# A change to a kernel

A Trainium2 kernel in Tile. Each change is traced through the code before it is run; then its result is given, and at the end why.

## The inputs

From the reference program:

~~~python
D_MODEL = 1024
BATCH = 1
SEQ = 1024
DEPTH = 1
DEC_BATCH = 1
DEC_SEQ = 32
PAST_LEN = 256
CHUNK = 64
GLA_HEADS = 4
GLA_DK = 64
GLA_DV = 128
GLA_LR = 16
GLA_GATE_TAU = 16.0
GDN_HEADS = 4
GDN_DK = 128
GDN_DV = 128
CONV_W = 4
GLA_QK = GLA_HEADS * GLA_DK
GLA_V = GLA_HEADS * GLA_DV
GDN_QK = GDN_HEADS * GDN_DK
GDN_V = GDN_HEADS * GDN_DV
GDN_QKV = 2 * GDN_QK + GDN_V
D_MIX = GLA_V + GDN_V
IN_SIZES = (GLA_QK, GLA_QK, GLA_V, GLA_LR, GLA_V, GDN_QKV, GDN_HEADS, GDN_HEADS, GDN_V)
N_IN = GLA_QK * 2 + GLA_V * 2 + GLA_LR + GDN_QKV + 2 * GDN_HEADS + GDN_V
PEER_HEADS = 8
PEER_QDIM = 256
PEER_HALF = PEER_QDIM // 2
N_KEYS = 128
N_EXPERTS = N_KEYS * N_KEYS
PEER_TOPK = 16
PEER_BLOCK = 256
NORM_EPS = 1e-6
kernel_name = "hymba_gla_gdn_peer_stream_step"
_drawn_inputs = setup_inputs
def setup_inputs(seed: int = 0) -> dict:
    key = jax.random.key(seed)
    ks = jax.random.split(key, 24)
    f32 = jnp.float32
    nrm = lambda k, shape, scale: jax.random.normal(k, shape, f32) * scale
    dt = jnp.exp(jax.random.uniform(ks[12], (DEPTH, GDN_HEADS), f32, math.log(1e-3), math.log(1e-1)))
    return {
        "x_prompt": nrm(ks[0], (BATCH, SEQ, D_MODEL), 1.0),
        "x_sample": nrm(ks[1], (DEC_BATCH, DEC_SEQ, D_MODEL), 1.0),
        "state_gla": nrm(ks[2], (DEPTH, DEC_BATCH, GLA_HEADS, GLA_DK, GLA_DV), 0.1),
        "state_gdn": nrm(ks[3], (DEPTH, DEC_BATCH, GDN_HEADS, GDN_DK, GDN_DV), 0.1),
        "state_gdn_conv": nrm(ks[4], (DEPTH, DEC_BATCH, CONV_W - 1, GDN_QKV), 1.0),
        "norm_mix_w": 1.0 + nrm(ks[5], (DEPTH, D_MODEL), 0.02),
        "w_in": nrm(ks[6], (DEPTH, D_MODEL, N_IN), D_MODEL ** -0.5),
        "gla_w_gk2": nrm(ks[7], (DEPTH, GLA_LR, GLA_QK), GLA_LR ** -0.5),
        "gla_b_gk": nrm(ks[8], (DEPTH, GLA_QK), 0.1),
        "gla_norm_w": 1.0 + nrm(ks[9], (DEPTH, GLA_DV), 0.02),
        "gdn_conv_w": nrm(ks[10], (DEPTH, CONV_W, GDN_QKV), CONV_W ** -0.5),
        "gdn_a_log": jnp.log(jax.random.uniform(ks[11], (DEPTH, GDN_HEADS), f32, 1.0, 16.0)),
        "gdn_dt_bias": jnp.log(jnp.expm1(dt)),
        "gdn_norm_w": 1.0 + nrm(ks[13], (DEPTH, GDN_DV), 0.02),
        "w_out": nrm(ks[14], (DEPTH, D_MIX, D_MODEL), D_MIX ** -0.5),
        "norm_ffn_w": 1.0 + nrm(ks[15], (DEPTH, D_MODEL), 0.02),
        "peer_wq": nrm(ks[16], (DEPTH, D_MODEL, PEER_HEADS * PEER_QDIM), D_MODEL ** -0.5),
        "peer_k1": nrm(ks[17], (DEPTH, PEER_HEADS, N_KEYS, PEER_HALF), PEER_HALF ** -0.5),
        "peer_k2": nrm(ks[18], (DEPTH, PEER_HEADS, N_KEYS, PEER_HALF), PEER_HALF ** -0.5),
        "peer_u": nrm(ks[19], (DEPTH, N_EXPERTS, D_MODEL), D_MODEL ** -0.5),
        "peer_v": nrm(ks[20], (DEPTH, N_EXPERTS, D_MODEL), D_MODEL ** -0.5),
        "norm_final_w": 1.0 + nrm(ks[21], (D_MODEL,), 0.02),
    }
def setup_inputs(seed=0):
    import zlib
    import numpy as np
    out = dict(_drawn_inputs(seed))
    spreads = {}
    factors = {'gla_norm_w': 6.87,
     'gdn_norm_w': 7.304,
     'norm_ffn_w': 8.0,
     'peer_wq': 4.343,
     'peer_k1': 4.385,
     'peer_k2': 4.439,
     'peer_u': 4.698,
     'peer_v': 4.214,
     'norm_final_w': 2.745}
    for name, (base, spread) in spreads.items():
        noise = np.random.default_rng([zlib.crc32(name.encode()), seed]).standard_normal(out[name].shape)
        drawn = base * np.exp(spread * noise) if base else spread * noise
        out[name] = __import__('jax').numpy.asarray(drawn.astype(out[name].dtype))
    for name, factor in factors.items():
        out[name] = (out[name] * factor).astype(out[name].dtype)
    return out
~~~

## The kernel

This version passes the check below. Parts that the changes do not touch are left out, as marked.

~~~python
# ... lines 1 to 4 stand in the diff
from concourse import mybir
from concourse._compat import with_exitstack
from concourse.masks import make_identity
F32 = mybir.dt.float32
F32R = mybir.dt.float32r
I32 = mybir.dt.int32
U32 = mybir.dt.uint32
U8 = mybir.dt.uint8
# ... lines 13 to 17 left out
P = 128
D = 1024
KB = D // P
SEQ = 1024
DEC = 32
NT = SEQ // P
NTOK = SEQ + DEC
TILES = list(range(NT)) + ["S"]
# ... lines 26 to 28 left out
NCAND = 50
LENS = [16, 8, 5, 4, 3, 2, 2, 2]
OFFS = [0, 16, 24, 29, 33, 36, 38, 40, 42, 43, 44, 45, 46, 47, 48, 49]
PROJ = [[0, 1, "S"], [2, 3, 4], [5, 6, 7]]
GROUPS = [[0], [1, "S"], [2, 3], [4, 5], [6, 7]]
# ... lines 34 to 46 stand in the diff
@with_exitstack
def layer_kernel(ctx: ExitStack, tc: tile.TileContext, A: dict):
    nc = tc.nc
    mm = nc.tensor.matmul
    const = ctx.enter_context(tc.tile_pool(name="const", bufs=1))
    dram = ctx.enter_context(tc.tile_pool(name="dram", bufs=1, space=bass.MemoryType.DRAM))
    psum = ctx.enter_context(tc.tile_pool(name="psum", bufs=1, space=bass.MemoryType.PSUM))
    gs = ctx.enter_context(tc.tile_pool(name="gs", bufs=1, side="right"))
    rctx = ExitStack()
    rt = rctx.enter_context(tc.tile_pool(name="rt", bufs=1))
    mctx = ExitStack()
    mc = mctx.enter_context(tc.tile_pool(name="mc", bufs=1))
    mx = mctx.enter_context(tc.tile_pool(name="mx", bufs=1))
    nbank = [0]
    def bank(name, stream=None):
        if stream is None:
            nbank[0] += 1
            stream = ("rt", "gla", "rt", "gla", "gdA", "gdB")[nbank[0] % 6]
        return psum.tile([P, 512], F32, name=name, tag=stream, bufs=1 if stream in ("gdA", "gdB") else 2)
# ... lines 66 to 92 left out
    def ntok(t):
        return DEC if t == "S" else P
    xres, h2d, xdram = {}, {}, {}
    h2Td = dram.tile([P, KB, len(DENSE) * P], F32, name="h2Td")
    where, d_sm, d_qk, d_cv, d_tm = {}, [], [], [], []
    for g, ts in enumerate(PROJ):
        for i, t in enumerate(ts):
            where[t] = g, i
        n = i * P + ntok(t)
        d_sm.append(dram.tile([64, n], F32, name=f"d_sm{g}"))
        d_qk.append(dram.tile([P, 4, n], F32, name=f"d_qk{g}"))
        d_cv.append(dram.tile([P, 12, n], F32, name=f"d_cv{g}"))
        d_tm.append(dram.tile([3, n, 512], F32, name=f"d_tm{g}"))
# ... lines 106 to 119 left out
    def transpose_rows(dst, off, src, n, halves=(0, 1), stream=None):
        for half in halves:
            p = bank("ptr", stream)
            for j in range(4):
                b = (half * 4 + j if len(halves) == 2 else j) * P
                nc.tensor.transpose(p[:, j * P:j * P + n], src[:n, b:b + P],
                                    ident[:n, :n])
            nc.scalar.copy(dst[:, half * 4:half * 4 + 4, off:off + n],
                           p.rearrange("p (j t) -> p j t", j=4)[:, :, :n])
# ... lines 129 to 139 left out
    for g, ts in enumerate(PROJ):
        aA.append(mc.tile([P, len(ts), 4], F32, name=f"aA{g}"))
        egA.append(mc.tile([P, len(ts), 12], F32, name=f"egA{g}"))
        nrA.append(mc.tile([P, len(ts), 20], F32, name=f"nrA{g}"))
# ... lines 144 to 147 left out
    def frame_gates(g, p1, smT, dtb, nexa):
        ni = len(PROJ[g])
        a, eg = aA[g], egA[g]
# ... lines 151 to 154 left out
        for i0, i1, n in pieces(g):
# ... lines 156 to 162 left out
        e = p1.tile(S3, F32, name="ge")
# ... lines 164 to 180 left out
    def frame_norms(g, p1, ss, ib):
        ni = len(PROJ[g])
        nr = nrA[g]
        for i0, i1, n in pieces(g):
# ... lines 185 to 194 left out
    pk = {}
    def project(g):
        tiles = PROJ[g]
        ni = len(tiles)
        N = (ni - 1) * P + ntok(tiles[-1])
        first, last = g == 0, g == len(PROJ) - 1
        sample = tiles[-1] == "S"
# ... lines 202 to 222 left out
        for i, t in enumerate(tiles):
# ... lines 224 to 230 left out
            for half in range(2):
# ... lines 232 to 235 left out
                ks = slice(half * 4, half * 4 + 4)
# ... lines 237 to 247 left out
        def row_tile():
            return p1.tile([P, 3 * P], F32, name="row", bufs=2)
        if first:
            cw = pk["cw"] = p1.tile([P, 12, 4], F32, name="cw")
            nc.scalar.dma_start(cw, A["convw"])
            pk["gw"] = p1.tile([P, 2, P], F32, name="gw")
# ... lines 254 to 256 left out
            pk["hist"] = p1.tile([P, 12, 3], F32, name="hist")
            nc.vector.memset(pk["hist"], 0.0)
            pk["tails"] = p1.tile([P, 12, 3], F32, name="tails")
# ... lines 260 to 274 left out
        for u in range(16):
# ... lines 276 to 285 left out
            ci = p1.tile([P, 3 * P + 3], F32, name="ci", bufs=1)
# ... lines 287 to 299 left out
            if b < 8:
                sq = p1.tile([P, 3 * P], F32, name="sq", bufs=1)
                nc.scalar.activation(sq[:, :L], row[:, :L], AF.Square)
                pn = bank("pn", "rt")
                for i, t in enumerate(tiles):
                    n, o = ntok(t), i * P + (3 if t == "S" else 0)
                    mm(pn[:n, i:i + 1], sq[:, o:o + n], ones[:, 0:1], start=True, stop=True)
                for i0, i1, n in pieces(g):
                    nc.scalar.copy(ss[:n, i0:i1, b], pn[:n, i0:i1])
            if b == 7:
                frame_norms(g, p1, ss, ib)
            nc.scalar.dma_start(d_cv[g][:, b, 0:nf], row[:, 0:nf])
            if sample:
                nc.scalar.dma_start(d_cv[g][:, b, nf:], row[:, nf + 3:L])
            yield None
        for u in range(6):
            c, hf = divmod(u, 2)
            acc = [pbank("ptm") for _ in range((ni + 1) // 2)]
            ps = [acc[i // 2][:, (i % 2) * 256:(i % 2) * 256 + 256] for i in range(ni)]
            for kh in range(4):
                w = chunk(A["win_t"][u, kh])
                for i, t in enumerate(tiles):
                    n = ntok(t)
                    for k in range(2):
                        kb = kh * 2 + k
                        mm3(ps[i][:n], (hh[:, kb, i * P:i * P + n], hl[:, kb, i * P:i * P + n]), (w[0][:, k], w[1][:, k]),
                            kb == 0 and i % 2 == 0, kb == KB - 1, skip_group_check=True)
                yield None
            for i, t in enumerate(tiles):
                n = ntok(t)
                o = p1.tile([P, 256], F32, name="o", bufs=2)
# ... lines 331 to 334 left out
                    o3 = o[:n].rearrange("p (h e) -> p h e", h=2)
                    nc.vector.tensor_tensor(o3, o3, bc(gw[:n, c - 1, None, :], [n, 2, P]), op=ALU.mult)
                nc.scalar.dma_start(d_tm[g][c, i * P:i * P + n, hf * 256:(hf + 1) * 256], o[:n])
            yield None
        if sample:
# ... lines 340 to 365 stand in the diff
            nc.sync.dma_start(xres[t][:ntok(t)], A["xs"] if t == "S" else A["xp"][t * P:(t + 1) * P, :])
        for half in range(8):
            w = rt.tile([P, KB, P], F32, name="wch", tag="wqb", bufs=4)
            nc.sync.dma_start(w, A["wout"][half])
            for t in tiles:
                n = ntok(t)
                p = bank("pwo", "rt")
                for kb in range(KB):
# ... lines 374 to 379 stand in the diff
            nc.scalar.dma_start(xdram[t], xres[t][:n])
    def route(tiles):
        offs = {}
        N = 0
        for t in tiles:
            offs[t] = N
            N += ntok(t)
        h2T = rt.tile([P, KB, N], F32, name="h2T", bufs=1)
        nffn = rt.tile([P, D], F32, name="nffn", tag="wqb", bufs=4)
        nc.scalar.dma_start(nffn, bass.AP(tensor=A["nffn"].tensor, offset=A["nffn"].offset, ap=[[0, P], [1, D]]))
        for t in tiles:
            n = ntok(t)
# ... lines 392 to 394 left out
            transpose_rows(h2T, offs[t], h2, n, stream="rt")
            if t in DENSE:
                i = DENSE.index(t)
# ... lines 398 to 401 left out
        vt = {t: rt.tile([P, 16, 16], F32, name="vt", bufs=2) for t in tiles}
        it = {t: rt.tile([P, 16, 16], U16, name="it", bufs=2) for t in tiles}
        for b in range(16):
            w = rt.tile([P, KB + 1, P], F32, name="wqb", tag="wqb", bufs=4)
            nc.sync.dma_start(w, A["wq"][b])
            p = bank("pq", "rt")
            for kb in range(KB):
                mm(p[:, :N], w[:, kb, :], h2T[:, kb, :], start=(kb == 0), stop=(kb == KB - 1))
            qb = rt.tile([P, N], F32, name="qb", bufs=2)
            nc.scalar.copy(qb, p[:, :N])
            ps = bank("psc", "rt")
            for i, t in enumerate(tiles):
                n = ntok(t)
                mm(ps[:n, i * P:(i + 1) * P], qb[:, offs[t]:offs[t] + n], w[:, KB, :], start=True, stop=True)
            for i, t in enumerate(tiles):
                n = ntok(t)
                sc = rt.tile([P, P], F32, name="sc", bufs=2)
                nc.scalar.copy(sc[:n], ps[:n, i * P:(i + 1) * P])
                sc2 = rt.tile([P, P], F32, name="sc2", bufs=2)
                nc.vector.max(vt[t][:n, b, 0:8], sc[:n])
                nc.vector.max_index(it[t][:n, b, 0:8], vt[t][:n, b, 0:8], sc[:n])
# ... lines 423 to 486 stand in the diff
                mm(pa[h % 2][:n, c * w:(c + 1) * w], kh[r:r + 64, c, :], qh[r:r + 64, c, :], start=True, stop=True)
            for h in range(4):
                src = pa[h % 2][:n, (h // 2) * w:(h // 2 + 1) * w]
                dst, msk = att[:n, h, :], lmu[:n, (lv if lv >= 0 else 7), :n]
                if lv >= 0:
                    src = src.rearrange("p (b x) -> p b x", x=s)
                    dst = dst.rearrange("p (b x) -> p b x", x=2 * s)[:, :, s:]
# ... lines 494 to 509 stand in the diff
               start=True, stop=True)
        for c in range(2):
            nc.vector.scalar_tensor_tensor(S[:, c, :], S[:, c, :], eG[:, c, n - 1:n], pS[:, c * P:(c + 1) * P],
# ... lines 513 to 519 stand in the diff
            mix = mx.tile([P, 512], F32, name="mix")
        ss = mx.tile([P, 4], F32, name="hn_ss" + which, bufs=1)
        junk = mx.tile([P, P], F32, name="hn_junk" + which)
        for h in range(4):
            nc.scalar.activation(junk[:n], o[h], AF.Square, accum_out=ss[:n, h:h + 1])
        if rq is not None:
            nc.vector.tensor_tensor(ss[:n], ss[:n], rq[:n, 4:8], op=ALU.mult)
        nc.scalar.activation(ss[:n], ss[:n], AF.Ln, bias=eps[:n], scale=1.0 / 128)
        nc.scalar.activation(ss[:n], ss[:n], AF.Exp, scale=-0.5)
        if rq is not None:
            nc.vector.tensor_tensor(ss[:n], ss[:n], rq[:n, 0:4], op=ALU.mult)
        for h in range(4):
            nc.vector.scalar_tensor_tensor(mix[:n, h * P:(h + 1) * P], o[h],
                                           ss[:n, h:h + 1], gate[:n, h * P:(h + 1) * P],
                                           op0=ALU.mult, op1=ALU.mult)
# ... lines 535 to 588 stand in the diff
            def upd(x, p, half):
                xv = x[:n].rearrange("p h (b x) -> p (h b) x", x=2 * s)[:, :, half * s:(half + 1) * s]
# ... lines 591 to 597 stand in the diff
                    mm(p3[:n, h * w:(h + 1) * w], XT[:n, h, :], blk(T1[:n, h, :], 0), start=True, stop=True)
            for h in range(4):
                mm(p2[:n, h * w:(h + 1) * w], T1[:n, h, :], blk(XT[:n, h, :], 1), start=True, stop=True)
            if lv < nlv - 1:
                upd(X, p3, 0)
            upd(XT, p2, 1)
            yield None
        gdn_pending[t] = cv, nr, eg, XT, QK, g2
    def gdn_state(t):
        n = ntok(t)
        if t == "S":
            S = mx.tile([P, 4, P], F32, name="s2_S", tag="w2k", bufs=W2)
            nc.scalar.dma_start(S, A["sgdn"].rearrange("h d e -> d h e"))
        else:
            S = S2["P"]
        H4 = [P, 4, P]
        cv, nr, eg, XT, QK, g2 = gdn_pending.pop(t)
        nbr2 = nr[:, 16:20]
        pk = bank("pdk", "gdB")
        for h in range(4):
            nc.tensor.transpose(pk[:n, h * P:(h + 1) * P], cv[:, 4 + h, :], ident)
        kt = mx.tile(H4, F32, name="kt", tag="w2k", bufs=W2)
        nc.scalar.copy(kt[:n], pk[:n].rearrange("p (h d) -> p h d", h=4))
        yield None
        pv = bank("pdv", "gdB")
        for h in range(4):
            nc.tensor.transpose(pv[:n, h * P:(h + 1) * P], cv[:, 8 + h, :], ident)
        vy = mx.tile(H4, F32, name="vy", tag="w2k", bufs=W2)
        nc.vector.tensor_tensor(vy[:n], pv[:n].rearrange("p (h d) -> p h d", h=4),
                                bc(nr[:n, 8:12, None], [n, 4, P]), op=ALU.mult)
        yield None
        p = bank("pks", "gdB")
        for h in range(4):
            mm(p[:n, h * P:(h + 1) * P], cv[:, 4 + h, :], S[:, h, :], start=True, stop=True)
        ry = vy
        for h in range(4):
            nc.vector.scalar_tensor_tensor(ry[:n, h, :], p[:n, h * P:(h + 1) * P], eg[:n, h:h + 1], vy[:n, h, :],
                                           op0=ALU.mult, op1=ALU.subtract)
        yield None
        py = bank("py", "gdB")
        for h in range(4):
            mm(py[:n, h * P:(h + 1) * P], XT[:n, h, :], ry[:n, h, :], start=True, stop=True)
        z = mx.tile(H4, F32, name="z", tag="w2k", bufs=W2)
        nc.vector.tensor_tensor(z[:n], py[:n].rearrange("p (h d) -> p h d", h=4), bc(nbr2[:n, :, None], [n, 4, P]),
                                op=ALU.mult)
        zd = mx.tile(H4, F32, name="zd", tag="w2k", bufs=W2)
        nc.vector.tensor_tensor(out=zd[:n], in0=z[:n], in1=bc(eg[:n, 4:8, None], [n, 4, P]), op=ALU.mult)
        yield None
        p = bank("pqs", "gdB")
        for h in range(4):
            mm(p[:n, h * P:(h + 1) * P], cv[:, h, :], S[:, h, :], start=True, stop=True)
        o = mx.tile([P, 512], F32, name="od", tag="w2k", bufs=W2)
        o3 = o.rearrange("p (h d) -> p h d", h=4)
        nc.vector.tensor_tensor(o3[:n], p[:n].rearrange("p (h d) -> p h d", h=4), bc(eg[:n, 0:4, None], [n, 4, P]),
                                op=ALU.mult)
        yield None
        p = bank("pqz", "gdB")
        for h in range(4):
            mm(p[:n, h * P:(h + 1) * P], QK[:n, h, :], z[:n, h, :], start=True, stop=True)
        nc.vector.tensor_tensor(o[:n], o[:n], p[:n], op=ALU.add)
        yield None
        p = bank("pds", "gdB")
        for h in range(4):
            mm(p[:, h * P:(h + 1) * P], kt[:n, h, :], zd[:n, h, :], start=True, stop=True)
        for h in range(4):
            nc.vector.scalar_tensor_tensor(S[:, h, :], S[:, h, :], eg[:, 8 + h:9 + h], p[:, h * P:(h + 1) * P],
                                           op0=ALU.mult, op1=ALU.add)
        yield None
        if t == "S":
            nc.scalar.dma_start(A["o_gdn_s"].rearrange("h d e -> d h e"), S)
        head_norm(n, [o[:n, h * P:(h + 1) * P] for h in range(4)], nr, g2, o)
        yield None
        transpose_rows(mixT[t], 0, o, n, halves=[1], stream="gdB")
    def select(t, vt, it):
        n = ntok(t)
# ... lines 673 to 696 left out
        i1 = rt.tile([P, 8, 16], U16, name="i1", bufs=4)
        nc.scalar.copy(i1[:n], bc(i4[:n, :, 0, 0:1], S3))
        base = rt.tile([P, 8, 16], F32, name="base")
        nc.vector.memset(base, 0.0)
        for q in range(1, 16):
            nc.vector.copy_predicated(i1[:n], M4[:n, q - 1], bc(i4[:n, :, 0, q:q + 1], S3))
# ... lines 703 to 714 left out
        i2 = rt.tile([P, 8, 16], U16, name="i2", bufs=4)
        nc.scalar.copy(i2[:n], T[:n, :, :, 0])
        gate = (rt if t in DENSE else gs).tile([P, P], F32, name="gate", bufs=4 if t in DENSE else 5)
        g3 = gate.rearrange("p (h k) -> p h k", h=8)
        nc.vector.tensor_tensor(g3[:n], sc[:n], bc(sc[:n, :, 0:1], [n, 8, 16]), op=ALU.subtract)
        nc.scalar.activation(gate[:n], gate[:n], AF.Exp)
        gsum = rt.tile([P, 8], F32, name="gsum")
        nc.vector.tensor_reduce(out=gsum[:n], in_=g3[:n], axis=AX.X, op=ALU.add)
        nc.vector.reciprocal(gsum[:n], gsum[:n])
# ... lines 724 to 730 stand in the diff
        nc.scalar.copy(ff[:, 1, :], i2)
        p = bank("pgt", "gla")
        nc.tensor.transpose(p[:, 0:P], ff[:, 0, :], ident)
        nc.tensor.transpose(p[:, P:2 * P], ff[:, 1, :], ident)
        nc.tensor.transpose(p[:, 2 * P:3 * P], gate, ident)
        fw = gx.tile([P, 3, P], F32, name="gmf")
        nc.scalar.copy(fw, p[:, :3 * P].rearrange("p (a t) -> p a t", a=3))
        f1, f2, gT = [fw[:, i, :] for i in range(3)]
        neg = gx.tile([P, 2, P], F32, name="neg")
        nf1, ngT = neg[:, 0, :], neg[:, 1, :]
        nc.scalar.mul(nf1, f1, -1.0)
        nc.scalar.mul(ngT, gT, -1.0)
        for ch in range(P // GT):
            st = gx.tile([P, P, GT], F32, name="gst", bufs=2)
            for q in range(GT // 4):
                t0 = ch * GT + q * 4
                Aq = gx.tile([P, 4, P], F32, name="gA", tag="gab", bufs=4)
                Bq = gx.tile([P, 4, P], F32, name="gB", tag="gab", bufs=4)
                nc.vector.tensor_tensor(Bq, bc(iota128[:, None, :], [P, 4, P]), bc(f2[:, t0:t0 + 4, None], [P, 4, P]),
                                        op=ALU.is_equal)
                if GA[q % 4] == "a":
                    for j in range(4):
                        c = slice(t0 + j, t0 + j + 1)
                        nc.scalar.activation(Aq[:, j, :], iota128, AF.Abs, bias=nf1[:, c])
                        nc.scalar.activation(Aq[:, j, :], Aq[:, j, :], AF.Relu, scale=ngT[:, c], bias=gT[:, c])
                elif GA[q % 4] == "d":
                    for j in range(4):
                        nc.vector.tensor_scalar(Aq[:, j, :], iota128, f1[:, t0 + j:t0 + j + 1],
                                                gT[:, t0 + j:t0 + j + 1], op0=ALU.is_equal, op1=ALU.mult)
                else:
                    nc.vector.tensor_tensor(Aq, bc(iota128[:, None, :], [P, 4, P]),
                                            bc(f1[:, t0:t0 + 4, None], [P, 4, P]), op=ALU.is_equal)
                    for j in range(4):
                        nc.scalar.activation(Aq[:, j, :], Aq[:, j, :], AF.Copy, scale=gT[:, t0 + j:t0 + j + 1])
                pm = bank("pgm", ("gla", "gdA", "gla", "gdB")[q % 4])
                for j in range(4):
# ... lines 767 to 772 stand in the diff
        hl = dn.tile([P, KB, M], F32R, name="hl")
        hh = dn.tile([P, KB, M], F32R, name="hh")
        hp = []
        for kb in range(KB):
            hx = dn.tile([P, M], F32, name="hx", tag="w", bufs=2)
            nc.sync.dma_start(hx, h2Td[:, kb, :])
            hp.append(split(hh[:, kb, :], hl[:, kb, :], hx))
        return hp
    def dense(hp):
        M = len(DENSE) * P
        acc = []
        for t in DENSE:
            a = dv.tile([P, D], F32, name=f"acc{t}")
            nc.scalar.dma_start(a, xdram[t])
            acc.append(a)
        vrows = A["v"].rearrange("(a b) d -> b a d", b=P)
        for j in range(P // CB):
            G = dv.tile([P, len(DENSE), P // GT, CB, GT], F32, name="G", bufs=2)
            nc.sync.dma_start(G, gd[:, j].rearrange("p t c (b f) -> p t c b f", b=CB))
            ws, vs = [], []
            for b in range(CB):
                blk = j * CB + b
                ux = dv.tile([P, KB, P], F32, name="ux", tag="vx", bufs=4)
                nc.sync.dma_start(ux, A["ut"][blk])
                uh = dv.tile([P, KB, P], F32R, name="uh", bufs=2)
                ul = dv.tile([P, KB, P], F32R, name="ul", bufs=2)
                u = split(uh, ul, ux)
                pD = bank("pD", "rt")
                for kb in range(KB):
                    mm3(pD[:, :M], (u[0][:, kb, :], u[1][:, kb, :]), hp[kb], kb == 0, kb == KB - 1)
# ... lines 803 to 805 left out
                nc.vector.tensor_tensor(w3, w3, G[:, :, :, b, :].rearrange("p t c f -> p (t c) f"), op=ALU.mult)
                wh = dv.tile([P, M], F32R, name="wh", bufs=CB)
                wl = dv.tile([P, M], F32R, name="wl", bufs=CB)
                ws.append(split(wh, wl, w))
# ... lines 810 to 813 left out
                vs.append(split(vh, vl, vx))
            for ti in range(len(DENSE)):
                for half in range(2):
                    p = bank("pV", ("gla", ("gdA", "gdB")[ti % 2])[half])
# ... lines 818 to 835 left out
    def prepare_rows(t, i1, i2, gate):
# ... lines 837 to 842 left out
        if t == "S":
# ... lines 844 to 851 left out
            gate = gs.tile([P, 32], F32, name="gateS")
# ... lines 853 to 859 left out
    def u_phase(t, ei, eiT, gate):
# ... lines 861 to 882 left out
        with tc.high_priority():
            nc.scalar.activation(act[:, :ns], act[:, :ns], AF.Gelu_apprx_tanh)
            nc.vector.tensor_tensor(act[:, :ns], act[:, :ns], gate[:, :ns], op=ALU.mult)
            pw = bank("pw", "pv")
# ... lines 887 to 895 left out
    def v_phase(t):
        eiT, wT = ready[t]
        nr = ntok(t) // 4
        pv = [bank("pv0", "pv"), bank("pv1", "pv")]
        W4 = wT[:, :4 * nr].rearrange("p (c r) -> p c r", c=4)
        for r in range(nr):
            wd = gp.tile([P, 4, 32], F32, name="wd", bufs=3)
# ... lines 903 to 905 left out
            for c in range(4):
                tok = c * nr + r
                g = gp.tile([P, D], F32, name="vg", bufs=VB)
                nc.gpsimd.indirect_dma_start(out=g, out_offset=None, in_=A["v"],
                                             in_offset=idx_of(eiT[:, tok:tok + 1]))
                vs.append(g)
                yield None
            for half in range(2):
                for c in range(4):
                    mm(pv[half][c * 32:(c + 1) * 32, :], wd[:, c, :],
                       vs[c][:, half * 512:(half + 1) * 512], start=(r == 0), stop=(r == nr - 1),
                       tile_position=(0, c * 32), skip_group_check=True)
        x = gp.tile([P, D], F32, name="xf", tag="vg", bufs=VB)
        if t == "S":
            nc.gpsimd.memset(x, 0.0)
            for c in range(4):
                nc.sync.dma_start(x[c * 32:c * 32 + nr], xdram[t][c * nr:(c + 1) * nr, :])
# ... lines 923 to 927 left out
        nf = gp.tile([P, D], F32, name="nf", tag="vg", bufs=VB)
        load_nfin(nf)
        final_norm(x, gp, nf)
        if t == "S":
            for c in range(4):
                nc.scalar.dma_start(A["ys"][c * nr:(c + 1) * nr, :], x[c * 32:c * 32 + nr])
        else:
            nc.scalar.dma_start(A["yp"][t * P:(t + 1) * P, :], x)
    def urgent(gen):
        while True:
            with tc.high_priority():
# ... lines 939 to 948 stand in the diff
        gens = [g for g in gens if g is not None]
        while gens:
            for g in list(gens):
# ... lines 952 to 961 stand in the diff
    lmw = mc.tile([P, P], F32, name="lmw", tag="eps2")
    lmu = mc.tile([P, 8, P], U8, name="lmu")
    nc.gpsimd.memset(lmt, 1.0)
    for i in range(7):
# ... lines 966 to 985 left out
    S1, S2 = {}, {}
    S1["P"] = mc.tile([P, 2, P], F32, name="s1_P")
    S2["P"] = mc.tile([P, 4, P], F32, name="s2_P")
    nc.gpsimd.memset(S1["P"], 0.0)
# ... lines 990 to 1035 stand in the diff
    dense(hp)
    prev = None
    for t in [t for g in GROUPS for t in g if t not in DENSE]:
        weave(urgent(v_phase(prev)) if prev is not None else None, u_phase(t, *sel[t]))
        prev = t
    weave(urgent(v_phase(prev)))
OUTS = dict(yp=(SEQ, D), ys=(DEC, D), o_gla_p=(4, 64, 128), o_gdn_p=(4, 128, 128), o_conv_p=(128, 12, 3),
            o_gla_s=(4, 64, 128), o_gdn_s=(4, 128, 128), o_conv_s=(128, 12, 3))
def prepare(x_prompt, x_sample, state_gla, state_gdn, state_gdn_conv, norm_mix_w, w_in, gla_w_gk2, gla_b_gk,
            gla_norm_w, gdn_conv_w, gdn_a_log, gdn_dt_bias, gdn_norm_w, w_out, norm_ffn_w, peer_wq, peer_k1,
            peer_k2, peer_u, peer_v, norm_final_w):
    w = np.asarray(w_in)[0]
    edges = np.cumsum([0, 256, 256, 512, 16, 512, 1536, 4, 4, 512])
    gq, gk, gv, glr, gg, dqkv, da, db, dz = [w[:, a:b] for a, b in zip(edges[:-1], edges[1:])]
    def rows(m):
        return m.reshape(KB, P, m.shape[1]).transpose(1, 0, 2)
    wc = np.concatenate([gq, gk, dqkv, gv, gg, dz], 1)
    wsm = np.zeros((D, P), w.dtype)
    wsm[:, 0:16], wsm[:, 36:40], wsm[:, 40:44] = glr, da, db
    def parts(m, k):
        return rows(m).reshape(P, KB // k, k, m.shape[1]).transpose(1, 0, 2, 3)
    win_c = np.stack([parts(wc[:, i:i + P], 4) for i in range(0, 2048, P)])
    win_t = np.stack([parts(wc[:, i:i + 256], 2) for i in range(2048, 3584, 256)])
    wo = np.asarray(w_out)[0]
    wqm = np.asarray(peer_wq)[0]
    k1, k2 = np.asarray(peer_k1)[0], np.asarray(peer_k2)[0]
    k12 = np.stack([k1, k2], 1).reshape(16, P, P).transpose(2, 0, 1)
    return dict(
        xp=np.asarray(x_prompt)[0], xs=np.asarray(x_sample)[0],
        sgla=np.asarray(state_gla)[0, 0], sgdn=np.asarray(state_gdn)[0, 0],
        sconv=np.asarray(state_gdn_conv)[0, 0].reshape(3, 12, P).transpose(2, 1, 0),
        nmix=np.asarray(norm_mix_w), nffn=np.asarray(norm_ffn_w), nfin=np.asarray(norm_final_w)[None],
        win_c=win_c, win_t=win_t, win_s=parts(wsm, 4),
        gk2=np.asarray(gla_w_gk2)[0], bgk=np.asarray(gla_b_gk), glanw=np.asarray(gla_norm_w),
        gdnnw=np.asarray(gdn_norm_w), convw=np.asarray(gdn_conv_w)[0].reshape(4, 12, P).transpose(2, 1, 0),
        alog=np.asarray(gdn_a_log), dtb=np.asarray(gdn_dt_bias),
        wout=np.stack([rows(wo[:, i:i + P]) for i in range(0, D, P)]),
        wq=np.stack([np.concatenate([rows(wqm[:, b * P:(b + 1) * P]), k12[:, b:b + 1]], 1) for b in range(16)]),
        ut=np.asarray(peer_u)[0].reshape(P, P, KB, P).transpose(1, 3, 2, 0),
        u=np.asarray(peer_u)[0], v=np.asarray(peer_v)[0])
def kernel(**inputs):
    import concourse.bacc as bacc
    from concourse.bass_utils import run_bass_kernel_spmd
    nc = bacc.Bacc("TRN2", target_bir_lowering=False, num_devices=1)
    arrays, A = {}, {}
    for name, a in prepare(**inputs).items():
        a = np.ascontiguousarray(a)
        arrays[name] = a
        A[name] = nc.dram_tensor(name, a.shape, mybir.dt.from_np(a.dtype), kind="ExternalInput").ap()
    for name, shape in OUTS.items():
        A[name] = nc.dram_tensor(name, shape, F32, kind="ExternalOutput").ap()
# ... lines 1087 to 1093 left out
~~~

## The check

Each version is built for the chip and then run in the instruction-level simulator with its race detector on. The run must end, and the outputs must be finite and agree with the reference within bounds. A version can fail by a data race, a semaphore race, a deadlock, NaN or inf, wrong values, a read of memory that it has not written, or a refusal by the build. The simulator fills memory that was never written with NaN and refuses most reads of bytes that still belong to an earlier tile. Tile gives a tile its slot at its first write; tiles of one tag take their slots in the order in which the code first writes them, while other ready work may be reordered; a deadlock over slots is found when the kernel is built.

## Change 1, to the kernel above

~~~diff
--- before.py
+++ after.py
@@ -1,4 +1,5 @@
 from contextlib import ExitStack
+from itertools import chain
 import numpy as np
 import concourse.bass as bass
 import concourse.tile as tile
@@ -34,13 +35,17 @@
 DENSE = [2, 3, 4, 5]
 CB = 4
 GA = "xxax"
+SB = {"s_w2k_128": 9, "s_w1k_256": 4, "s_w1k_64": 6, "s_qh": 2}
+COMING = {1: [0, 1], 2: [2, 3, 4]}
+CP = 2
+BGN = [0, 0, 13, 13, 13, 13, 13, 13, 13]
+GMN = 2
 WB = 2
 WS = 0
 UB = 3
 VB = 5
 W2 = 11
 TM = 4
-STEPS_ = [[13, 13, None], [13, 13, None]]
 GT = 32
 def bc(ap, shape):
     return ap.to_broadcast(shape)
@@ -340,26 +345,28 @@
             nc.scalar.dma_start(A["o_conv_s"], tails)
         if last:
             nc.scalar.dma_start(A["o_conv_p"], hist)
-    def mixers(t, prev, *others):
-        parts = list(others) + ([gdn_state(prev)] if prev is not None else [])
-        if t is not None:
-            n = ntok(t)
-            g, c0 = where[t][0], where[t][1] * P
-            sml = mx.tile([64, n], F32, name="sml", bufs=2)
-            nc.sync.dma_start(sml, d_sm[g][:, c0:c0 + n])
-            nc.vector.memset(sml[32:33], 1.0)
-            qk = mx.tile([P, 4, n], F32, name="qk", bufs=2)
-            nc.sync.dma_start(qk, d_qk[g][:, :, c0:c0 + n])
-            cv = mx.tile([P, 12, n], F32, name="cv", bufs=2)
-            nc.sync.dma_start(cv, d_cv[g][:, :, c0:c0 + n])
-            tm = []
-            for c in range(3):
-                x = mx.tile([P, 512], F32, name=f"tm{c}", tag="tm", bufs=TM)
-                nc.sync.dma_start(x[:n], d_tm[g][c, c0:c0 + n, :])
-                tm.append(x)
-            mixT[t] = rt.tile([P, KB, n], F32, name="mixT", bufs=3)
-            parts += [gdn_free(t, cv, tm[2]), gla(t, qk, sml[:33], tm[0], tm[1])]
-        weave(*parts)
+    def inputs(t):
+        n = ntok(t)
+        g, c0 = where[t][0], where[t][1] * P
+        sml = mtile(t, [64, n], "sml", bufs=2)
+        nc.sync.dma_start(sml, d_sm[g][:, c0:c0 + n])
+        nc.vector.memset(sml[32:33], 1.0)
+        qk = mtile(t, [P, 4, n], "qk", bufs=2)
+        nc.sync.dma_start(qk, d_qk[g][:, :, c0:c0 + n])
+        cv = mtile(t, [P, 12, n], "cv", bufs=2)
+        nc.sync.dma_start(cv, d_cv[g][:, :, c0:c0 + n])
+        tm = []
+        for c in range(3):
+            x = mx.tile([P, 512], F32, name=f"tm{c}", tag="tm", bufs=TM)
+            nc.sync.dma_start(x[:n], d_tm[g][c, c0:c0 + n, :])
+            tm.append(x)
+        mixT[t] = rt.tile([P, KB, n], F32, name="mixT", tag="mixS" if t == "S" else "mixT", bufs=1 if t == "S" else 3)
+        return gdn_free(t, cv, tm[2]), gla(t, qk, sml[:33], tm[0], tm[1])
+    def mtile(t, shape, name, tag=None, bufs=1):
+        if t != "S":
+            return mx.tile(shape, F32, name=name, tag=tag or name, bufs=bufs)
+        tag = "s_" + (f"{tag}_{int(np.prod(shape[1:]))}" if tag in ("w1k", "w2k") else name)
+        return sp.tile(shape, F32, name=name, tag=tag, bufs=SB.get(tag, 1))
     def out_proj(tiles):
         for t in tiles:
             xres[t] = rt.tile([P, D], F32, name="xr", bufs=2)
@@ -374,6 +381,7 @@
                     mm(p[:n, :P], mixT[t][:, kb, :], w[:, kb, :], start=(kb == 0), stop=(kb == KB - 1))
                 xs = xres[t][:n, half * P:(half + 1) * P]
                 nc.vector.tensor_tensor(xs, xs, p[:n, :P], op=ALU.add)
+            yield None
         for t in tiles:
             n = ntok(t)
             xdram[t] = dram.tile([n, D], F32, name=f"xd_{t}")
@@ -423,64 +431,70 @@
                 nc.vector.match_replace(sc2[:n], vt[t][:n, b, 0:8], sc[:n], NEG)
                 nc.vector.max(vt[t][:n, b, 8:16], sc2[:n])
                 nc.vector.max_index(it[t][:n, b, 8:16], vt[t][:n, b, 8:16], sc2[:n])
+            yield None
         for t in tiles:
             sel[t] = select(t, vt[t], it[t])
+            yield None
+    def routing(tiles):
+        yield from out_proj(tiles)
+        yield from route(tiles)
     def gla(t, qk, glrT, gv, g1):
         n = ntok(t)
+        st = "rt" if t == "S" else "gla"
         if t == "S":
-            S = mx.tile([P, 2, P], F32, name="s1_S", tag="w1k", bufs=8)
+            S = mtile(t, [P, 2, P], "s1_S", tag="w1k", bufs=8)
             nc.scalar.dma_start(S, A["sgla"].rearrange("(c two) d e -> (two d) c e", two=2))
         else:
             S = S1["P"]
-        px = bank("pgx", "gla")
+        px = bank("pgx", st)
         mm(px[:n, :256], glrT, gk2, start=True, stop=True)
-        xg = mx.tile([P, 256], F32, name="xg", tag="w1k", bufs=8)
+        xg = mtile(t, [P, 256], "xg", tag="w1k", bufs=8)
         nc.scalar.copy(xg[:n], px[:n, :256])
-        la = mx.tile([P, 256], F32, name="la", tag="w1k", bufs=8)
+        la = mtile(t, [P, 256], "la", tag="w1k", bufs=8)
         nc.vector.scalar_tensor_tensor(la[:n], xg[:n], -1.0, xg[:n], op0=ALU.mult, op1=ALU.min)
         nc.scalar.activation(la[:n], la[:n], AF.Exp)
         nc.scalar.activation(la[:n], la[:n], AF.Ln, bias=ones[:n, 0:1])
         nc.vector.scalar_tensor_tensor(la[:n], xg[:n], 0.0, la[:n], op0=ALU.min, op1=ALU.subtract)
-        pg = bank("pgc", "gla")
+        pg = bank("pgc", st)
         for c in range(2):
             mm(pg[:, c * n:(c + 1) * n], la[:n, c * P:(c + 1) * P], tri[:n, :n], start=True, stop=True)
-        G = mx.tile([P, 2, n], F32, name="G", tag="w1k", bufs=8)
+        G = mtile(t, [P, 2, n], "G", tag="w1k", bufs=8)
         nc.scalar.activation(G, pg[:, :2 * n].rearrange("p (c t) -> p c t", c=2), AF.Copy, scale=1.0 / 16.0)
-        eG = mx.tile([P, 2, n], F32, name="eG", tag="w1k", bufs=8)
+        eG = mtile(t, [P, 2, n], "eG", tag="w1k", bufs=8)
         nc.scalar.activation(eG, G, AF.Exp)
-        qe = mx.tile([P, 2, n], F32, name="qe", tag="w1k", bufs=8)
+        qe = mtile(t, [P, 2, n], "qe", tag="w1k", bufs=8)
         nc.vector.tensor_tensor(qe, qk[:, 0:2], eG, op=ALU.mult)
-        pr = bank("pgr", "gla")
+        pr = bank("pgr", st)
         mm(pr[:n, :256], stc[:n, :n], la[:n], start=True, stop=True)
-        kd = mx.tile([P, 256], F32, name="kd", tag="w1k", bufs=8)
+        kd = mtile(t, [P, 256], "kd", tag="w1k", bufs=8)
         nc.scalar.activation(kd[:n], pr[:n, :256], AF.Exp, scale=1.0 / 16.0)
-        pk = bank("pgk", "gla")
+        pk = bank("pgk", st)
         for c in range(2):
             nc.tensor.transpose(pk[:n, c * P:(c + 1) * P], qk[:, 2 + c, :], ident)
         nc.vector.tensor_tensor(kd[:n], kd[:n], pk[:n, :256], op=ALU.mult)
         yield None
-        att = mx.tile([P, 4, n], F32, name="att", tag="att", bufs=1)
+        att = mtile(t, [P, 4, n], "att", tag="att", bufs=1)
         nc.vector.memset(att, 0.0)
         for lv in range(-1, n.bit_length() - 1):
             if lv < 0:
                 qh, kh = qk[:, 0:2], qk[:, 2:4]
             else:
                 s = 1 << lv
-                E = mx.tile([P, 2, n], F32, name="E", tag="w1k", bufs=8)
+                E = mtile(t, [P, 2, n], "E", tag="w1k", bufs=8)
                 G4 = G.rearrange("p c (b x) -> p c b x", x=2 * s)
                 E4 = E.rearrange("p c (b x) -> p c b x", x=2 * s)
                 ref = bc(G4[:, :, :, s - 1:s], [P, 2, n // (2 * s), s])
                 nc.vector.tensor_tensor(E4[:, :, :, 0:s], ref, G4[:, :, :, 0:s], op=ALU.subtract)
                 nc.vector.tensor_tensor(E4[:, :, :, s:], G4[:, :, :, s:], ref, op=ALU.subtract)
                 nc.scalar.activation(E, E, AF.Exp)
-                qh = mx.tile([P, 2, n // 2], F32, name="qh", bufs=2)
-                kh = mx.tile([P, 2, n], F32, name="kh", tag="w1k", bufs=8)
+                qh = mtile(t, [P, 2, n // 2], "qh", bufs=2)
+                kh = mtile(t, [P, 2, n], "kh", tag="w1k", bufs=8)
                 for c in range(2):
                     nc.vector.tensor_tensor(out=qh[:, c].rearrange("p (b x) -> p b x", x=s),
                                             in0=qk[:, c].rearrange("p (b x) -> p b x", x=2 * s)[:, :, s:],
                                             in1=E4[:, c, :, s:], op=ALU.mult)
                 nc.vector.tensor_tensor(kh, qk[:, 2:4], E, op=ALU.mult)
-            pa = [bank("pga0", "gla"), bank("pga1", "gla")]
+            pa = [bank("pga0", st), bank("pga1", st)]
             w = n if lv < 0 else n // 2
             for h in range(4):
                 c, r = h // 2, (h % 2) * 64
@@ -494,16 +508,16 @@
                     msk = msk.rearrange("p (b x) -> p b x", x=2 * s)[:, :, s:]
                 nc.vector.copy_predicated(dst, msk, src)
             yield None
-        po = [bank("pgo0", "gla"), bank("pgo1", "gla")]
+        po = [bank("pgo0", st), bank("pgo1", st)]
         oh = [po[h % 2][:n, (h // 2) * P:(h // 2 + 1) * P] for h in range(4)]
         for h in range(4):
             c, r = h // 2, (h % 2) * 64
             mm(oh[h], qe[r:r + 64, c, :], S[r:r + 64, c, :], start=True, stop=False)
             mm(oh[h], att[:n, h, :], gv[:n, h * P:(h + 1) * P], start=False, stop=True)
         yield None
-        mix = head_norm(n, oh, None, g1)
-        yield None
-        pS = bank("pgs", "gla")
+        mix = head_norm(n, oh, None, g1, sp.tile([P, 512], F32, name="s_mix") if t == "S" else None)
+        yield None
+        pS = bank("pgs", st)
         for h in range(4):
             c, r = h // 2, (h % 2) * 64
             mm(pS[r:r + 64, c * P:(c + 1) * P], kd[:n, h * 64:(h + 1) * 64], gv[:n, h * P:(h + 1) * P],
@@ -513,7 +527,7 @@
                                            op0=ALU.mult, op1=ALU.add)
         if t == "S":
             nc.scalar.dma_start(A["o_gla_s"].rearrange("(c two) d e -> (two d) c e", two=2), S)
-        transpose_rows(mixT[t], 0, mix, n, halves=[0], stream="gla")
+        transpose_rows(mixT[t], 0, mix, n, halves=[0], stream=st)
     def head_norm(n, o, rq, gate, mix=None):
         which = "A" if rq is None else "B"
         if mix is None:
@@ -535,54 +549,55 @@
         return mix
     def gdn_free(t, cv, g2):
         n = ntok(t)
+        st = "rt" if t == "S" else "gdA"
         g, i = where[t]
         nr, eg, a, br2 = nrA[g][:, i, :], egA[g][:, i, :], aA[g][:, i, :], nrA[g][:, i, 12:16]
-        am = mx.tile([P, 4, n], F32, name="am", tag="w2k", bufs=W2)
+        am = mtile(t, [P, 4, n], "am", tag="w2k", bufs=W2)
         for h in range(4):
             nc.scalar.activation(am[:n, h, :], stc[:n, :n], AF.Copy, scale=a[:n, h:h + 1])
-        pd = bank("pdd", "gdA")
+        pd = bank("pdd", st)
         for h in range(4):
             mm(pd[:n, h * n:(h + 1) * n], am[:n, h, :], tri[:n, :n], start=True, stop=True)
-        dec = mx.tile([P, 4, n], F32, name="dec", tag="w2k", bufs=W2)
+        dec = mtile(t, [P, 4, n], "dec", tag="w2k", bufs=W2)
         nc.scalar.activation(dec[:n], pd[:n, :4 * n].rearrange("p (h t) -> p h t", h=4), AF.Exp)
         nc.vector.tensor_tensor(out=dec[:n], in0=dec[:n], in1=bc(tri[:n, None, :n], [n, 4, n]), op=ALU.mult)
         yield None
-        pc = bank("pdc", "gdA")
+        pc = bank("pdc", st)
         for h in range(4):
             mm(pc[:n, h * n:(h + 1) * n], cv[:, 4 + h, :], cv[:, 4 + h, :], start=True, stop=True)
         yield None
-        LT = mx.tile([P, 4, n], F32, name="LT", tag="w2k", bufs=W2)
+        LT = mtile(t, [P, 4, n], "LT", tag="w2k", bufs=W2)
         for h in range(4):
             nc.vector.scalar_tensor_tensor(LT[:n, h, :], pc[:n, h * n:(h + 1) * n], br2[:n, h:h + 1],
                                            dec[:n, h, :], op0=ALU.mult, op1=ALU.mult)
         yield None
-        pq = bank("pdq", "gdA")
+        pq = bank("pdq", st)
         for h in range(4):
             mm(pq[:n, h * n:(h + 1) * n], cv[:, 4 + h, :], cv[:, h, :], start=True, stop=True)
-        QK = mx.tile([P, 4, n], F32, name="QK", tag="w2k", bufs=W2)
+        QK = mtile(t, [P, 4, n], "QK", tag="w2k", bufs=W2)
         nc.vector.tensor_tensor(QK[:n], pq[:n, :4 * n].rearrange("p (h t) -> p h t", h=4), dec[:n], op=ALU.mult)
         def v3(p):
             return p[:n, :4 * n].rearrange("p (h t) -> p h t", h=4)
-        X = mx.tile([P, 4, n], F32, name="X", tag="w2k", bufs=W2)
-        XT = mx.tile([P, 4, n], F32, name="XT", tag="w2k", bufs=W2)
+        X = mtile(t, [P, 4, n], "X", tag="w2k", bufs=W2)
+        XT = mtile(t, [P, 4, n], "XT", tag="w2k", bufs=W2)
         idb = bc(ident[:n, None, :n], [n, 4, n])
         nlv = n.bit_length() - 1
         for lv in range(nlv):
             if lv == 0:
-                ML = mx.tile([P, 4, n], F32, name="ML", tag="w2k", bufs=W2)
+                ML = mtile(t, [P, 4, n], "ML", tag="w2k", bufs=W2)
                 nc.vector.tensor_tensor(ML[:n], LT[:n], bc(lm0[:n, None, :n], [n, 4, n]), op=ALU.mult)
                 nc.vector.tensor_tensor(XT[:n], idb, ML[:n], op=ALU.subtract)
-                p = bank("pi0", "gdA")
+                p = bank("pi0", st)
                 for h in range(4):
                     nc.tensor.transpose(p[:n, h * n:(h + 1) * n], ML[:n, h, :], ident[:n, :n])
                 nc.vector.tensor_tensor(X[:n], idb, v3(p), op=ALU.subtract)
                 yield None
                 continue
             s = 1 << lv
-            p1 = bank("pi1", "gdA")
+            p1 = bank("pi1", st)
             for h in range(4):
                 mm(p1[:n, h * n:(h + 1) * n], LT[:n, h, :], X[:n, h, :], start=True, stop=True)
-            T1 = mx.tile([P, 4, n], F32, name="T1", tag="w2k", bufs=W2)
+            T1 = mtile(t, [P, 4, n], "T1", tag="w2k", bufs=W2)
             nc.vector.tensor_tensor(T1[:n], v3(p1), bc(lmt[:n, lv, None, :n], [n, 4, n]), op=ALU.mult)
             def blk(x, half):
                 return x.rearrange("p (b x) -> p b x", x=2 * s)[:, :, half * s:(half + 1) * s]
@@ -591,7 +606,7 @@
                 nc.vector.tensor_tensor(xv, xv, p[:n, :2 * n].rearrange("p (c x) -> p c x", x=s), op=ALU.subtract)
             yield None
             w = n // 2
-            p23 = bank("pi2", "gdA")
+            p23 = bank("pi2", st)
             p3, p2 = p23[:, :2 * n], p23[:, 2 * n:4 * n]
             if lv < nlv - 1:
                 for h in range(4):
@@ -724,7 +739,8 @@
         nc.vector.tensor_tensor(g3[:n], g3[:n], bc(gsum[:n, :, None], [n, 8, 16]), op=ALU.mult)
         i1, i2 = [x.rearrange("p h k -> p (h k)") for x in (i1, i2)]
         return (i1, i2, gate) if t in DENSE else prepare_rows(t, i1, i2, gate)
-    def gate_matrix(t, i1, i2, gate):
+    def gate_matrix(t):
+        i1, i2, gate = sel[t]
         ti = DENSE.index(t)
         ff = gx.tile([P, 2, P], F32, name="ff")
         nc.scalar.copy(ff[:, 0, :], i1)
@@ -767,6 +783,7 @@
                     mm(pm[:, j * P:(j + 1) * P], Aq[:, j, :], Bq[:, j, :], start=True, stop=True)
                 nc.scalar.copy(st[:, :, q * 4:q * 4 + 4].rearrange("p i t -> p t i"),
                                pm.rearrange("p (t i) -> p t i", t=4))
+                yield None
             nc.sync.dma_start(gd[:, :, ti, ch, :], st.rearrange("p (g c) t -> p g (c t)", c=CB))
     def dense_in():
         M = len(DENSE) * P
@@ -939,10 +956,11 @@
                 if next(gen, 0) == 0:
                     return
             yield None
-    def some(gen, n):
+    def some(gen, n, pace=1):
         while n is None or n > 0:
-            if next(gen, 0) == 0:
-                return
+            for _ in range(pace):
+                if next(gen, 0) == 0:
+                    return
             n = n and n - 1
             yield None
     def weave(*gens):
@@ -952,10 +970,10 @@
                 if next(g, 0) == 0:
                     gens.remove(g)
     ready = {}
-    STEPS = [list(x) for x in STEPS_]
     p1ctx = ExitStack()
     p1 = p1ctx.enter_context(tc.tile_pool(name="p1", bufs=1))
-    ge = ctx.enter_context(tc.tile_pool(name="ge", bufs=1, side="right"))
+    spctx = ExitStack()
+    sp = spctx.enter_context(tc.tile_pool(name="sp", bufs=1, side="right"))
     weave(project(0))
     lmt = mc.tile([P, 7, P], BF16, name="lmt")
     lm0 = mc.tile([P, P], F32, name="lm0")
@@ -990,46 +1008,44 @@
     nc.gpsimd.memset(S2["P"], 0.0)
     sel, mixT = {}, {}
     gdn_pending = {}
-    waiting = []
-    order = [(t, g) for g in GROUPS for t in g]
-    prev = None
-    coming = None
-    for k, (t, g) in enumerate(order + [(None, None)]):
-        if coming is None and len(STEPS) > 0:
-            coming, steps = project(len(PROJ) - len(STEPS)), list(STEPS.pop(0))
-        if coming is not None:
-            c = steps.pop(0)
-            mixers(t, prev[0] if prev else None, some(coming, c))
-            if not steps:
-                coming = None
-                if not STEPS:
-                    p1ctx.close()
-                    gp = ctx.enter_context(tc.tile_pool(name="gp", bufs=1, side="right", reuse_waits="tile"))
-        else:
-            mixers(t, prev[0] if prev else None)
-        if prev is not None and prev[0] == prev[1][-1]:
-            for f in waiting:
-                route(f)
-            waiting = []
-            if prev[1] is GROUPS[0]:
-                with tc.high_priority():
-                    out_proj(prev[1])
-                    route(prev[1])
-            else:
-                out_proj(prev[1])
-                waiting.append(prev[1])
-        prev = (t, g)
+    behind = iter(())
+    coming = {k: project(g) for g, ks in COMING.items() for k in ks[:1]}
+    for g, ks in COMING.items():
+        for k in ks[1:]:
+            coming[k] = coming[ks[0]]
+    for k in range(NT + 1):
+        parts = [some(behind, BGN[k])]
+        if k in coming:
+            last = coming[k] is not coming.get(k + 1)
+            parts.append(some(coming[k], None if last else 13, 1 if not last else CP))
+        if k:
+            parts.append(gdn_state(k - 1) if k != 2 else chain(gdn_state(1), gdn_state("S")))
+        if k == 0:
+            free_s, gla_s = inputs("S")
+        if k < NT:
+            parts += inputs(k)
+        if k < 2:
+            parts.append((free_s, gla_s)[k])
+        weave(*parts)
+        if k == 2:
+            spctx.close()
+            ge = ctx.enter_context(tc.tile_pool(name="ge", bufs=1, side="right", reuse_waits="tile"))
+        if k in coming and last and k + 1 not in coming:
+            p1ctx.close()
+            gp = ctx.enter_context(tc.tile_pool(name="gp", bufs=1, side="right", reuse_waits="tile"))
+        for g in GROUPS:
+            if k and max(t for t in g if t != "S") == k - 1:
+                if g is GROUPS[0]:
+                    with tc.high_priority():
+                        weave(routing(g))
+                else:
+                    behind = chain(behind, routing(g))
     nc.scalar.dma_start(A["o_gla_p"].rearrange("(c two) d e -> (two d) c e", two=2), S1["P"])
     nc.scalar.dma_start(A["o_gdn_p"].rearrange("h d e -> d h e"), S2["P"])
     mctx.close()
     gx = rctx.enter_context(tc.tile_pool(name="gx", bufs=1, reuse_waits="tile"))
     dn = ctx.enter_context(tc.tile_pool(name="dn", bufs=1, side="right", reuse_waits="tile"))
-    for t in DENSE[:2]:
-        gate_matrix(t, *sel[t])
-    for f in waiting:
-        route(f)
-    for t in DENSE[2:]:
-        gate_matrix(t, *sel[t])
+    weave(some(chain(*(gate_matrix(t) for t in DENSE)), None, GMN), some(behind, None))
     hp = dense_in()
     rctx.close()
     dv = ctx.enter_context(tc.tile_pool(name="dv", bufs=1, reuse_waits="tile"))
~~~

### Trace

**Step 1. Hunks in order.**
- Imports `chain`. Adds `SB`, `COMING`, `CP`, `BGN`, `GMN`; drops `STEPS_`. `TM = 4` and `W2 = 11` stay.
- `mixers` becomes `inputs(t)` plus `mtile`. The sample loads of `inputs` go to pool `sp` under `s_…` tags, except `tm`, which stays in `mx` under `tag="tm", bufs=TM`. `mixT` for S gets tag `mixS`.
- `out_proj` and `route` become generators, joined by `routing`.
- `gla` and `gdn_free`: tiles through `mtile`; S uses PSUM stream `"rt"`; S gets its own `s_mix`.
- `gate_matrix` becomes a generator that reads `sel[t]` late.
- `some` gains `pace`.
- Pool `sp` opens on the right; `ge` opens after k = 2.
- The main loop runs k = 0..8. S is split: `gdn_free` at k = 0, `gla` at k = 1, `gdn_state` at k = 2.
- The tail weaves `gate_matrix` with what is left of `behind`.

**Step 2. Are projections written before their readers?** `coming` is {0: project(1), 2: project(2)}, extended to k = 1 and to k = 3, 4. At k = 0, `last` is False, so 13 steps run. At k = 1, `coming[1] is not coming.get(2)` is true, so n is None and pace 2 runs project(1) to its end. `inputs(2)` at k = 2 reads group 1, which is then complete. project(2) ends at k = 4, and `inputs(5)` at k = 5 reads group 2. S and tile 0 belong to group 0, finished by `weave(project(0))`. `p1ctx.close()` fires only at k = 4, since k + 1 = 2 is in `coming` at k = 1. The code order is right.

**Step 3. `some` and `BGN`.** With n = 0 the loop body never runs and the generator ends at once. `next(gen, 0)` gives None for a step and 0 at the end, and `None == 0` is False. `BGN` has 9 entries for k = 0..8. Correct.

**Step 4. `sp` slots.** With n = 32, `s_w1k_256` holds `s1_S`, `xg`, `la`, `kd`: 4 tiles for 4 slots. `s_w1k_64` holds `G`, `eG`, `qe` through the levels, leaving 3 slots for `E` and `kh`, whose earlier copies are dead by then. `s_w2k_128` has `am`, `dec`, `LT`, `QK`, `X`, `XT`, `ML` and one `T1` per level; later `T1`s find `am`, `dec` and `ML` dead. 9 slots suffice. `XT` and `QK` stay until `gdn_state("S")` at k = 2, before `spctx.close()`.

**Step 5. `w2k` at k = 2, 11 slots.** `gdn_state(1)` starts holding `XT` and `QK`. In the fourth round the live set in code order is at most QK1, `kt`, `z`, `zd`, then `LT`, `QK`, `X`, `XT`, `ML`, with `dec` just dying: 10. `gdn_state("S")` adds `s2_S`, but starts only when state 1's tiles are dead: five tiles of its own plus five of `gdn_free(2)`. It fits.

**Step 6. PSUM stream `"rt"`, 2 banks.** `gla_s` takes `po` as two `"rt"` banks and holds them over one `yield`. It writes both without a yield between, and asks for no third bank before `head_norm` reads them. No cycle comes from this stream alone; the stream chosen by `pbank` is left out.

**Step 7. Tag `tm`, 4 slots: is it enough now that S is spread over three values of k?** At k = 0, `inputs("S")` runs first, then `inputs(0)`. The first writes are the DMAs, in this order: S.tm0 (`gv`), S.tm1 (`g1`), S.tm2 (`g2`), 0.tm0, 0.tm1, 0.tm2. The first four take the four slots. 0.tm1, the gate `g1` of tile 0, needs one of these four released:
- S.tm0 is last read by the `pS` matmul of `gla_s`.
- S.tm1 is last read by the `head_norm` of `gla_s`.
- S.tm2 is last read by the `head_norm` of `gdn_state("S")`, written at k = 2.
- 0.tm0 is last read by the `pS` matmul of `gla(0)`.

In the old code `mixers` loaded three per step, with only one gate (`tm[2]`) left from the previous tile: 3 + 1 = 4. Now the S tiles outlive the loads of tile 0.

**Step 8. Can 0.tm0 be released without 0.tm1?** In `gla(0)`, `po` is two banks of `"gla"`, a stream with 2 buffers. `head_norm` reads both through `o[h]` in the `scalar_tensor_tensor` that also reads `gate`, which is 0.tm1. `pS = bank("pgs", st)` is a later `"gla"` bank, so its first write needs a `po` bank released. That release needs the gate multiply, which needs 0.tm1. Blocked.

**Step 9. Can the scheduler hoist `gla_s`, since other ready work may be reordered?** Most of `gla_s` depends only on `sp` tiles and `"rt"` banks, so hoisting would seem to free S.tm0 and S.tm1. But its `head_norm(n, oh, None, g1, …)` has `rq is None`, so `which` is "A", and `ss = mx.tile([P, 4], F32, name="hn_ss" + which, bufs=1)` is still the `mx` tile shared with `gla(0)`. Only `mix` was moved to `sp`. First writes within a tag follow code order, and `gla(0)` finishes in the weave of k = 0, so its `ss` comes first. That `ss` is last read by the `scalar_tensor_tensor` on `ss[:n, h:h + 1]` and `gate`, which is 0.tm1. So the `ss` of `gla_s` waits on 0.tm1 and S.tm1 is not released. `gla_s` also cannot write `pS`: both `"rt"` banks hold its `po` until that same `head_norm`. S.tm0 is not released either.

**Step 10. S.tm2.** `gdn_state("S")` uses stream `"gdB"`, one bank, after every bank of `gdn_state(0)` and `gdn_state(1)`. The last of state 0 is `transpose_rows(mixT[t], 0, o, …, stream="gdB")`, which follows a `head_norm` reading 0.tm2. That tile comes after 0.tm1 in tag order. Blocked as well.

**Step 11. The cycle.** 0.tm1 waits for a slot, and all four holders wait, directly or through `hn_ssA`, the `"gla"` banks or `"gdB"`, for the multiply that reads 0.tm1. None of these edges depends on the left-out lines or on timing.

**Step 12. Remaining places.** `mixS` has a slot of its own, written by `gla_s` and `gdn_state("S")` before `routing([1, "S"])` joins `behind` at k = 2. In the tail, `sel[4]` and `sel[5]` must exist before their `gate_matrix` begins. 32 steps per tile at 2 per round give 32 rounds for the first two tiles, and how far `behind` has gone by then is longer to count; it cannot be met before the cycle. The added `sp` tiles are small at n = 32, roughly 15 KiB per partition, and the full space total cannot be formed from the printed lines.

**Step 13. Forecast.** Ordering of DRAM data and the new `sp` tags hold up. The slot cycle on `tm` at k = 0 is certain on every schedule, and the build should find it before anything runs: a deadlock.

Verdict before the run: it deadlocks (chance of passing: 6 in 100).

### Result

The version deadlocked.

~~~text
DeadlockException: Deadlock detected!
Tile base_8898 (needed by I-8899, InstMemset from kernel.py::715) is waiting for a slot of tag 'base' (without tag= or offset=, a tile's tag is its name) of pool 'rt' (bufs=1); all of that tag's slots are held by base_5131.
Tile tm1_1905 (needed by I-1906, InstDMACopy from kernel.py::361) is waiting for a slot of tag 'tm' of pool 'mx' (bufs=4); all of that tag's slots are held by tm0_1889, tm0_1903, tm1_1891, tm2_1893.
Tile x_5207 (needed by I-5208, InstDMACopy from kernel.py::215) is waiting for a slot of tag 'xr' of pool 'rt' (bufs=2); all of that tag's slots are held by x_5203, xr_4571.
Tile sml_6279 (needed by I-6280, InstDMACopy from kernel.py::352) is waiting for a slot of tag 'sml' (without tag= or offset=, a tile's tag is its name) of pool 'mx' (bufs=2); all of that tag's slots are held by sml_2939, sml_5189.
Tile qk_6282 (needed by I-6283, InstDMACopy from kernel.py::355) is waiting for a slot of tag 'qk' (without tag= or offset=, a tile's tag is its name) of pool 'mx' (bufs=2); all of that tag's slots are held by qk_2942, qk_5192.
Tile att_5311 (needed by I-5312, InstMemset from kernel.py::477) is waiting for a slot of tag 'att' (without tag= or offset=, a tile's tag is its name) of pool 'mx' (bufs=1); all of that tag's slots are held by att_3262.
Tile pgs_2834 (needed by I-2835, InstMatmult from kernel.py::523) is waiting for a slot of tag 'gla' of pool 'psum' (bufs=2); all of that tag's slots are held by pgo0_2665, pgo1_2666.
Tile cv_6284 (needed by I-6285, InstDMACopy from kernel.py::357) is waiting for a slot of tag 'cv' (without tag= or offset=, a tile's tag is its name) of pool 'mx' (bufs=2); all of that tag's slots are held by cv_2944, cv_5194.
Tile ci_5928 (needed by I-5929, InstTensorCopy from kernel.py::292) is waiting for a slot of tag 'ci' (without tag= or offset=, a tile's tag is its name) of pool 'p1' (bufs=1); all of that tag's slots are held by ci_5832.
[cut]
~~~

## Trying a fix

Steps 7 to 11 found it: `tm1_1905` is tile 0's gate, `tm0_1889`, `tm1_1891`, `tm2_1893` belong to S, `tm0_1903` to tile 0, and `pgs_2834` is the blocked `pS`. The printed list is cut. S needs `tm` slots of its own while `sp` lives; raising `TM` would keep them in `mx` afterwards.

~~~diff
--- before.py
+++ after.py
@@ -358,5 +358,5 @@
         tm = []
         for c in range(3):
-            x = mx.tile([P, 512], F32, name=f"tm{c}", tag="tm", bufs=TM)
+            x = mtile(t, [P, 512], f"tm{c}", tag="tm", bufs=TM)
             nc.sync.dma_start(x[:n], d_tm[g][c, c0:c0 + n, :])
             tm.append(x)
@@ -516,5 +516,5 @@
             mm(oh[h], att[:n, h, :], gv[:n, h * P:(h + 1) * P], start=False, stop=True)
         yield None
-        mix = head_norm(n, oh, None, g1, sp.tile([P, 512], F32, name="s_mix") if t == "S" else None)
+        mix = head_norm(n, oh, None, g1, g1 if t == "S" else None)
         yield None
         pS = bank("pgs", st)
~~~

`mtile` gives S the tags `s_tm0` to `s_tm2`, so `tm` again carries three loads plus one old gate: four slots. The three tiles add 6 KiB per partition to `sp`; writing the normalised S rows over their gate removes the 2 KiB of `s_mix`, and each multiply reads and writes the same elements. Net growth is 4 KiB, beside a full space total that cannot be formed. Space, or a second cycle through `"rt"` in left-out lines, is the main risk; a pass is likelier. Chance of passing: 72 in 100.

The patched version was refused by the build.

~~~text
ValueError: Not enough space for pool "sp" with 18.875 kb per partition, max_allocated=0 in MemoryType.SB. There was 16.0625 kb per partition left
  Pool allocated at kernel.py:976
  line 1104, in kernel: layer_kernel(tc, A)
~~~

### A second try, on top of the first

The first try's cause is untested: the build stopped on space before any schedule, so its patch fell short. Pool `sp` asks for 18.875 KiB and 16.0625 are left. Its counts: `s_w2k_128` 9 of 0.5, `s_w1k_256` 4 of 1, `s_w1k_64` 6 of 0.25, the three gates and values 6, `s_cv` 1.5, `s_qk` 0.5, `s_att` 0.5, `s_qh` 0.25, `s_sml` 0.125. A repair must supply 2.8125 KiB. At least two counts exceed what is live in code order. `gdn_free("S")` peaks at five: `LT`, `QK`, `XT`, `X` and one `T1`, since `am`, `dec` and `ML` are dead by then. `gla_s` peaks at three 256-wide tiles: `s1_S`, `xg`, `la`; `kd` comes after the last read of `xg`. Five and three slots save 2 and 1 KiB, and no lifetime changes.

~~~diff
--- before.py
+++ after.py
@@ -36,5 +36,5 @@
 CB = 4
 GA = "xxax"
-SB = {"s_w2k_128": 9, "s_w1k_256": 4, "s_w1k_64": 6, "s_qh": 2}
+SB = {"s_w2k_128": 5, "s_w1k_256": 3, "s_w1k_64": 6, "s_qh": 2}
 COMING = {1: [0, 1], 2: [2, 3, 4]}
 CP = 2
~~~

`sp` falls to 15.875 KiB, under 16.0625. Each reused slot waits only for reads earlier in code order within the same generator, so neither smaller count can close a cycle, and the `tm` repair stands. What stays open is a second deadlock that the first hid, above all over the `"rt"` banks that `gla_s` holds across a yield, or a fault in the tail. Both look acyclic in the printed lines. Chance of passing: 80 in 100.

The patched version passed the check.

The run confirms that separate gate and value slots for S, with five and three reused slots, build and give right values; the patched version was not run on a chip. The patch cures the fault for the check. It gives up spare slots in `sp`, 1 KiB more there than before the tries, and a separate `s_mix`. No hunk was tested alone. By the printed sizes, the shared gate tile and both smaller counts are all needed to make room for the three tiles that the first hunk moves into `sp`.

## Why change 1 failed

The rule that decides the case, that tiles of one tag are first written in the order in which the code writes them, comes from the check's text; the message supplies the holders. Before the change, `mixers` handled one tile at a time, so the tag carried three loads and one gate left from the previous tile: 3 + 1 slots.

On a chip. The build stops while the instructions are being ordered, so no program exists and nothing reaches a chip.

The trace in hindsight. The forecast was right. Step 7 decided it, naming the four holders and the waiting `g1` that the message later lists; step 8's held `po` banks are printed too. Steps 9 and 10 closed the escape by hoisting, which the stop agrees with. Recounted: the `sp` tiles of the change come to 15,232 bytes, or 14.875 KiB, near step 12's figure, and 64 gate steps at 2 per round give 32 rounds. The patched version keeps the `w2k` count and passes with fewer `sp` slots than step 4 allowed, so its run bears out steps 4 and 5. Step 6 left `pbank` open and step 12 the full space total, both for lines not printed; the first try's refusal showed that only 16.0625 KiB were left for `sp`.

To carry over. When a tile's work is split over several loop trips, list every load of a shared tag in code order with its last reader, and check, for each load beyond the slot count, that at least one holder of a slot can be released without it.
